# A change to a kernel

A Trainium2 kernel in Tile for eight cores. Each change is traced through the code before it is run; then its result is given, and at the end why.

## The inputs

From the reference program:

~~~python
D_MODEL = 1024
BATCH = 1
SEQ = 512
DEPTH = 1
N_META = 16
CHUNK = 64
N_PAD = CHUNK - N_META
GLA_HEADS = 4
GLA_DK = 128
GLA_DV = 256
GLA_KEY = GLA_HEADS * GLA_DK
GLA_VAL = GLA_HEADS * GLA_DV
GATE_RANK = 16
GATE_TAU = 16.0
SSM_WIDTH = D_MODEL
SSM_GROUP = 16
SSM_GROUPS = SSM_WIDTH // SSM_GROUP
SSM_STATE = 64
D_FF = 4 * D_MODEL
EPS = 1e-6
Q_END = GLA_KEY
K_END = Q_END + GLA_KEY
V_END = K_END + GLA_VAL
R_END = V_END + GLA_VAL
A_END = R_END + GATE_RANK
U_END = A_END + SSM_WIDTH
G1_END = U_END + D_MODEL
IN_WIDTH = G1_END + D_MODEL
kernel_name = "hybrid_gla_s5_gated_block"
~~~

The reference program's inputs, by name, type and shape, before any split over the cores:

~~~text
x: bfloat16 [1, 512, 1024]
meta_tokens: bfloat16 [16, 1024]
g_mix_pre: bfloat16 [1, 1024]
w_in: bfloat16 [1, 1024, 6160]
w_gate_up: bfloat16 [1, 16, 512]
b_gate: bfloat16 [1, 512]
gla_norm_g: bfloat16 [1, 4, 256]
w_o_gla: bfloat16 [1, 1024, 1024]
a_re: bfloat16 [1, 64, 64]
a_im: bfloat16 [1, 64, 64]
log_step: bfloat16 [1, 64]
b_re: bfloat16 [1, 64, 64, 16]
b_im: bfloat16 [1, 64, 64, 16]
c_re: bfloat16 [1, 64, 16, 64]
c_im: bfloat16 [1, 64, 16, 64]
d_skip: bfloat16 [1, 1024]
w_glu: bfloat16 [1, 1024, 2048]
b_glu: bfloat16 [1, 2048]
w_out: bfloat16 [1, 1024, 1024]
g_mix_post: bfloat16 [1, 1024]
g_ffn_pre: bfloat16 [1, 1024]
w_ff1: bfloat16 [1, 1024, 4096]
w_ff2: bfloat16 [1, 4096, 1024]
g_ffn_post: bfloat16 [1, 1024]
~~~

## The kernel

This version passes the check below. Parts that the changes do not touch are left out, as marked.

~~~python
import math
import concourse.bass as bass
from concourse import mybir
from concourse.libnrt import PhysicalAddress, get_dma_mask_from_physical, logical_to_physical_core_id
P = 128
GROUPS = [list(range(8))]
ALL = ("core_a", "core_b", "hbm")
PAIR = ("core_a", "core_b")
def input_shard_spec():
    return {
        "x": (None, ALL, None),
        "w_gate_up": (None, None, PAIR),
        "b_gate": (None, PAIR),
        "gla_norm_g": (None, PAIR, "hbm"),
        "a_re": (None, ALL, None),
        "a_im": (None, ALL, None),
        "log_step": (None, ALL),
        "b_re": (None, ALL, None, None),
        "b_im": (None, ALL, None, None),
        "c_re": (None, ALL, None, None),
        "c_im": (None, ALL, None, None),
        "d_skip": (None, ALL),
# ... lines 23 to 25 left out
def kernel(tc, ins, outs):
    nc = tc.nc
    bf = mybir.dt.bfloat16
    f32 = mybir.dt.float32
    u16 = mybir.dt.uint16
    A = mybir.AluOpType
    AF = mybir.ActivationFunctionType
    X = mybir.AxisListType.X
    out = outs[0]
    V, S, G, T, SP = nc.vector, nc.scalar, nc.gpsimd, nc.tensor, nc.sync
    EPS = 1e-6
    TWO_PI = 2.0 * math.pi * (1.0 - 2.0e-7)
    MAGIC = 12582912.0
    def pos(s):
        return 2 * s if s < 4 else 15 - 2 * s
    with tc.sbuf_pool(name="sb", bufs=1) as pool, tc.psum_pool(name="ps", bufs=8) as pp:
        cnt = [0]
        def sb(shape, dt, name, tag=None):
            return pool.tile(shape, dt, name=name, tag=tag or name)
        def ps(shape=(P, 512), dt=f32, name=None):
            cnt[0] += 1
            return pp.tile(list(shape), dt, name=name or f"ps{cnt[0]}", tag="bank")
# ... lines 48 to 50 left out
        def after(inst, dep, why):
            tc.add_manual_dep(inst.ins, dep.ins.name,
                              mybir.DependencyInfo(mybir.DependencyClass.Sync, mybir.DependencyReason.DATA), reason=why)
        xT = sb([P, 4, 8, 2, 64], bf, "xT")
        xTf = [xT[:, q].rearrange("p r k t -> p r (k t)") for q in range(4)]
        ga = sb([P, 8, 512], bf, "ga")
        orr = sb([P, 8, 2, 64], bf, "orr")
# ... lines 58 to 64 left out
        S.dma_start(out=xo[64:80], in_=ins["meta_tokens"][:, :])
# ... lines 66 to 71 left out
        S.dma_start(out=prm[8:16].rearrange("g (f n) -> g f n", f=2), in_=ins["a_im"][0].unsqueeze(1).broadcast_to([8, 2, 64]))
        S.dma_start(out=prm[0:8].rearrange("g (f n) -> g f n", f=2), in_=ins["a_re"][0].unsqueeze(1).broadcast_to([8, 2, 64]))
        S.dma_start(out=prm[16:24].rearrange("g (s h) -> g s h", s=8), in_=ins["d_skip"][0].rearrange("(g h) -> g h", h=16).unsqueeze(1).broadcast_to([8, 8, 16]))
        ident = sb([P, P], bf, "ident")
        V.memset(ident[:], 0.0)
        G.affine_select(out=ident[:], in_=ident[:], pattern=[[-1, P]], compare_op=A.not_equal, fill=1.0, base=0, channel_multiplier=1)
        ls = sb([P, 8], bf, "ls")
        G.dma_start(out=ls[:], in_=ins["log_step"][0:1, :].broadcast_to([P, 8]))
# ... lines 80 to 87 left out
        G.dma_start(out=bgr[:], in_=ins["b_gate"][0:1, :])
        G.dma_start(out=prm2[16:17], in_=ins["gla_norm_g"][0])
        idp = sb([P, 8, 16], bf, "idp")
        for s_ in range(8):
            G.tensor_copy(idp[:, s_, :], ident[:, 16 * pos(s_):16 * pos(s_) + 16])
        def wload(name, start, n):
            t = sb([P, 8, n], bf, name)
            return t, SP.dma_start(out=t[:], in_=ins["w_in"][0, :, bass.ds(start, n)].rearrange("(k p) n -> p k n", p=P))
# ... lines 96 to 116 left out
        V.memset(sg[64:128], 1.0)
        nsg = sb([P, 2], f32, "nsg")
        for hf in range(2):
            for i, c in enumerate((1.0, TWO_PI)):
                V.memset(nsg[64 * hf:64 * hf + 64, i:i + 1], c * (1 - 2 * hf))
        rst = sb([P, 528], bf, "rst")
        V.memset(rst[:], 1.0)
        V.memset(rst[:, 0:1], 0.0)
        V.memset(rst[:, 16:528].rearrange("p (c t) -> p c t", t=64)[:, :, 0:1], 0.0)
        maskf = sb([P, 64], f32, "maskf")
        V.memset(maskf[:], 1.0)
# ... lines 128 to 134 left out
        mask = sb([P, 4, 64], u16, "mask")
        sq = sb([80, 1024], bf, "sq")
        ssx = sb([80, 2], f32, "ssx")
        S.activation(sq[:, 0:512], xo[:, 0:512], AF.Square, accum_out=ssx[:, 0:1])
        V.scalar_tensor_tensor(out=sq[:, 512:1024], in0=xo[:, 512:1024], scalar=1.0 / 1024, in1=xo[:, 512:1024], op0=A.mult, op1=A.mult, accum_out=ssx[:, 1:2])
        V.tensor_scalar(ssx[:, 1:2], ssx[:, 1:2], EPS, None, op0=A.add)
        V.memset(bbpad[:], 0.0)
        S.activation(ssx[:, 0:1], ssx[:, 0:1], AF.Ln, scale=1.0 / 1024, bias=ssx[:, 1:2])
        S.activation(ssx[:, 0:1], ssx[:, 0:1], AF.Exp, scale=-0.5)
        xn = sb([80, 1024], bf, "xn", "sq")
        ppm = ps((P, 32), bf)
        T.transpose(ppm[:], prm[:], ident[0:32, 0:32])
        prt = sb([P, 32], f32, "prt")
        ar, ai, dd, gpre = prt[:, 0:8], prt[:, 8:16], prt[:, 16:24], prt[:, 24:32]
        V.tensor_copy(prt[:], ppm[:])
        pxr = ps((P, 8, 64), bf)
        for k in range(8):
            T.transpose(pxr[:, k, :], xo[0:64, k * P:(k + 1) * P], ident[0:64, 0:64])
        xrT = sb([P, 8, 64], bf, "xrT")
        pw = ps()
        pt = [ps((P, 2, 80), bf) for q in range(4)]
        xs_ = sb([P, 8, 64], bf, "xs_")
        xTm = sb([P, 8, 16], bf, "xTm")
        for hf in range(2):
            V.tensor_scalar(xn[:, 512 * hf:512 * hf + 512], xo[:, 512 * hf:512 * hf + 512], ssx[:, 0:1], None, op0=A.mult)
            for q in (2 * hf, 2 * hf + 1):
                for j in range(2):
                    k = 2 * q + j
                    T.transpose(pt[q][:, j, :], xn[:, k * P:(k + 1) * P], ident[0:80, 0:80])
        def proj(w, n0=0, n=P):
            a_ = ps((n, 512))
            for k in range(8):
                T.matmul(a_[:], lhsT=w[:, k, n0:n0 + n], rhs=xT[:, k // 2, :, k % 2, :], start=(k == 0), stop=(k == 7))
            return a_
        def projm(w, n=P):
            a_ = ps((n, 16))
            for k in range(8):
                T.matmul(a_[:], lhsT=w[:, k, 0:n], rhs=xTm[:, k, :], start=(k == 0), stop=(k == 7))
            return a_
        def gather(dst, src, i):
            ca.remote_dma_broadcast_einops(dst, src, remote_sem=ca.sems[i], repeat="R p f -> S p R f")
            ca.wait_inc(ca.sems[i], 16, acquire=[dst])
        def a2a(dst, src, i):
            ca.remote_dma_broadcast_einops(dst, src, remote_sem=ca.sems[i], rearrange="R p S f -> S p R f")
            ca.wait_inc(ca.sems[i], 16, acquire=[dst])
# ... lines 180 to 184 left out
        V.tensor_copy(wa[:, :, 1, :], wa[:, :, 0, :])
        V.tensor_copy(ipad[:, :, 112:128], ident[:].rearrange("p (g h) -> p g h", h=16))
        for hf, (n1, n2) in enumerate((("b_re", "b_im"), ("b_im", "b_re"))):
            r = slice(hf * 64, hf * 64 + 64)
# ... lines 189 to 192 left out
        wv, _ = wload("wv", pid * 128 + 1024, 128)
        wr, _ = wload("wr", pid * 128 + 2048, 128)
        SP.dma_start(out=prm2[0:8], in_=ins["g_mix_post"][0].rearrange("(k p) -> k p", p=P))
        SP.dma_start(out=prm2[8:16], in_=ins["g_ffn_pre"][0].rearrange("(k p) -> k p", p=P))
# ... lines 197 to 219 left out
        prev = []
        def run_loads(n, dep=None):
            for i in range(n):
                o_, i_ = big.pop(0)
                d = SP.dma_start(out=o_, in_=i_)
                if i == 0 and dep is not None:
                    after(d, dep, "exchange first")
                prev.append(d)
                if len(prev) > 2:
                    after(d, prev[-3], "pace weight loads")
        run_loads(4)
        ddg = sb([P, 8, P], bf, "ddg")
        G.tensor_tensor(out=ddg[:], in0=idp[:].rearrange("p t h -> p (t h)").unsqueeze(1).broadcast_to([P, 8, P]), in1=dd.unsqueeze(2).broadcast_to([P, 8, P]), op=A.mult)
        dt_ = sb([P, 8], f32, "dt_")
        S.activation(dt_[:], ls[:], AF.Exp)
        S.copy(xrT[:], pxr[:])
        x1 = sb([P, 8], f32, "adt")
        V.tensor_tensor(out=x1[:], in0=ar, in1=dt_[:], op=A.mult)
        th = sb([P, 8], f32, "th")
        V.scalar_tensor_tensor(out=th[:], in0=ai, scalar=1.0 / (2 * math.pi), in1=dt_[:], op0=A.mult, op1=A.mult)
        magx = sb([P, 8, 17], f32, "magx")
        V.tensor_tensor(out=magx[:], in0=idx[:, 0:17].unsqueeze(1).broadcast_to([P, 8, 17]),
                        in1=x1[:].unsqueeze(2).broadcast_to([P, 8, 17]), op=A.mult)
        S.activation(magx[:], magx[:], AF.Exp)
        S.preload_act_table_set("silu_and_others")
        def frac(dst, src, tmp):
            V.tensor_scalar(tmp, src, MAGIC, -MAGIC, op0=A.add, op1=A.add)
            V.tensor_tensor(out=dst, in0=src, in1=tmp, op=A.subtract)
        t8a = sb([P, 8], f32, "t8a")
        frac(th[:], th[:], t8a[:])
        ang = sb([P, 8, 17], f32, "ang")
        angt = sb([P, 8, 17], f32, "angt")
        th8 = sb([P, 8], f32, "th8")
        V.tensor_scalar(th8[:], th[:], 8.0, None, op0=A.mult)
        V.tensor_tensor(out=ang[:], in0=idx[:, 0:17].unsqueeze(1).broadcast_to([P, 8, 17]),
                        in1=th[:].unsqueeze(2).broadcast_to([P, 8, 17]), op=A.mult)
        V.tensor_scalar(t8a[:], th8[:], MAGIC, -MAGIC, op0=A.add, op1=A.add)
        V.tensor_scalar(angt[:], ang[:], MAGIC, -MAGIC, op0=A.add, op1=A.add)
        V.tensor_tensor(out=th8[:], in0=th8[:], in1=t8a[:], op=A.subtract)
        V.tensor_tensor(out=ang[:], in0=ang[:], in1=angt[:], op=A.subtract)
        V.scalar_tensor_tensor(out=angt[:], in0=ang[:], scalar=-1.0, in1=ang[:], op0=A.mult, op1=A.max)
        sin1 = sb([P, 8, 17], f32, "sin1")
        cos1 = sb([P, 8, 17], f32, "cos1")
        S.activation(sin1[:], ang[:], AF.Sin, scale=TWO_PI)
        S.activation(cos1[:], angt[:], AF.Sin, scale=-TWO_PI, bias=hpi[:])
        ang2 = sb([P, 8, 67], f32, "ang2")
        ang2t = sb([P, 8, 67], f32, "ang2t")
        G.tensor_tensor(out=ang2[:], in0=idx[:, 17:84].unsqueeze(1).broadcast_to([P, 8, 67]),
                        in1=th8[:].unsqueeze(2).broadcast_to([P, 8, 67]), op=A.mult)
        d0 = sb([P, 8, 66], f32, "d0")
        G.tensor_copy(d0[:], magx[:, :, 8:9].broadcast_to([P, 8, 66]))
        G.memset(d0[:, :, 0:1], 0.0)
        for q in range(4):
            V.tensor_tensor(out=xTm[:, 2 * q:2 * q + 2], in0=pt[q][:, :, 64:80], in1=gpre[:, 2 * q:2 * q + 2].unsqueeze(2).broadcast_to([P, 2, 16]), op=A.mult)
        sq2 = sb([P, 2, 8], f32, "sq2")
        ari = prt[:, 0:16].rearrange("p (a g) -> p a g", a=2)
        V.tensor_tensor(out=sq2[:], in0=ari, in1=ari, op=A.mult)
        den = sb([P, 8], f32, "den")
        V.tensor_tensor(out=den[:], in0=sq2[:, 0], in1=sq2[:, 1], op=A.add)
        V.reciprocal(den[:], den[:])
        V.tensor_scalar(ang2t[:], ang2[:], MAGIC, -MAGIC, op0=A.add, op1=A.add)
        V.tensor_tensor(out=ang2[:], in0=ang2[:], in1=ang2t[:], op=A.subtract)
        mq = sb([P, 2, 2, 8], f32, "mq")
        V.tensor_tensor(out=mq[:, 0], in0=ari, in1=den[:].unsqueeze(1).broadcast_to([P, 2, 8]), op=A.mult)
        V.tensor_scalar(mq[:, 1, 0], mq[:, 0, 1], sg[:], -1.0, op0=A.mult, op1=A.mult)
        V.tensor_scalar(mq[:, 1, 1], mq[:, 0, 0], sg[:], None, op0=A.mult)
        V.scalar_tensor_tensor(out=ang2t[:], in0=ang2[:], scalar=-1.0, in1=ang2[:], op0=A.mult, op1=A.max)
        sint = sb([P, 8, 67], f32, "sint")
        cost = sb([P, 8, 67], f32, "cost")
        S.activation(sint[:], ang2[:], AF.Sin, scale=nsg[:, 1:2])
        S.activation(cost[:], ang2t[:], AF.Sin, scale=-TWO_PI, bias=hpi[:])
        G.tensor_copy(cld[:, 1, 0, :], cld[:, 0, 1, :])
        G.tensor_copy(cld[:, 1, 1, :], cld[:, 0, 0, :])
        G.tensor_scalar(wgu[:], wgu[:], -0.5, None, op0=A.mult)
        G.tensor_scalar(bgr[:], bgr[:], -1.0, None, op0=A.mult)
        ppm2 = ps((P, 19), bf)
        pc = ps((P, 2, P), bf)
        for i in range(6):
            T.matmul(pw[:], lhsT=ones[:], rhs=rst[:, 0:512], start=True, stop=True)
        pal, pu, pk = ps(), ps(), ps()
        pmm = ps((P, 3, 16))
        def alow(dst, k, r):
            a = 32 * (k % 4)
            T.matmul(dst[a:a + 32], lhsT=wa[:, k].rearrange("p a b -> p (a b)"), rhs=r, start=(k < 4), stop=(k >= 4), skip_group_check=True)
        for q in range(4):
            for w, a_ in ((wu, pu), (wk, pk)):
                for k in (2 * q, 2 * q + 1):
                    T.matmul(a_[:], lhsT=w[:, k, :], rhs=xT[:, q, :, k % 2, :], start=(k == 0), stop=(k == 7))
            if q == 2:
                T.transpose(pc[:, 0, :], cld[:, 0].rearrange("p a b -> p (a b)"), ident[:])
                T.transpose(pc[:, 1, :], cld[:, 1].rearrange("p a b -> p (a b)"), ident[:])
            if q == 0:
                for i, w in ((1, wu), (2, wk)):
                    for k in range(8):
                        T.matmul(pmm[:, i], lhsT=w[:, k, :], rhs=xTm[:, k, :], start=(k == 0), stop=(k == 7))
        uall = sb([P, 528], bf, "uall")
        S.copy(uall[:, 0:16], pmm[:, 1])
        S.copy(uall[:, 16:528], pu[:])
        pr = sb([P, 8, 17], f32, "pr")
        pi = sb([P, 8, 17], f32, "pi")
        V.tensor_tensor(out=pr[:], in0=magx[:], in1=cos1[:], op=A.mult)
        V.tensor_tensor(out=pi[:], in0=magx[:], in1=sin1[:], op=A.mult)
        prb_ = sb([P, 8, 17], bf, "prb_")
        pis = sb([P, 8, 17], bf, "pis")
        V.tensor_copy(prb_[:], pr[:])
        V.tensor_scalar(pis[:], pi[:], sg[:], None, op0=A.mult)
        prx = sb([P, 8, 8, 16], bf, "prx")
        pix = sb([P, 8, 8, 16], bf, "pix")
        S.copy(prx[:], prb_[:, :, 9:17].unsqueeze(3).broadcast_to([P, 8, 8, 16]))
        G.tensor_copy(pix[:], pis[:, :, 9:17].unsqueeze(3).broadcast_to([P, 8, 8, 16]))
        for k in range(8):
            alow(pmm[:, 0], k, xTm[:, k, :])
        for k in range(8):
            alow(pal, k, xT[:, k // 2, :, k % 2, :])
        al = sb([P, 528], bf, "al")
        km = sb([P, 16], bf, "km")
        S.copy(al[:, 0:16], pmm[:, 0])
        S.copy(al[:, 16:528], pal[:])
        S.copy(km[:], pmm[:, 2])
        u2 = sb([P, 8, 66], bf, "u2")
        pu2 = [ps((P, 2, 66)) for i in range(4)]
        for g2 in range(2):
            for s_ in range(8):
                o_ = 112 - 16 * pos(s_)
                for i in range(4):
                    r_ = slice(32 * i, 32 * i + 32)
                    T.matmul(pu2[i][:, g2, :], lhsT=ipad[r_, 2 * i + g2, o_:o_ + P], rhs=uall[r_, s_::8], start=(s_ == 0), stop=(s_ == 7))
        pg, pgm = ps(), ps((P, 16))
        T.matmul(pgm[:], lhsT=bgr[:], rhs=ones[0:1, 0:16], start=True, stop=False)
        T.matmul(pgm[:], lhsT=wgu[:], rhs=al[:, 0:16], start=False, stop=True)
        T.matmul(pg[:], lhsT=bgr[:], rhs=ones[0:1, :].unsqueeze(1).broadcast_to([1, 4, P]), start=True, stop=False)
        T.matmul(pg[:], lhsT=wgu[:], rhs=al[:, 16:528], start=False, stop=True)
        T.transpose(ppm2[:], prm2[:], ident[0:19, 0:19])
        pvt = proj(wv)
        zz = sb([P, 2, 8], f32, "zz")
        V.tensor_scalar(zz[:, 0], pr[:, :, 1], -1.0, None, op0=A.add)
        V.tensor_copy(zz[:, 1], pi[:, :, 1])
        pib = sb([P, 8, 9], bf, "pib")
        prs = sb([P, 8, 9], bf, "prs")
        for i in range(4):
            S.copy(u2[:, 2 * i:2 * i + 2, :], pu2[i][:])
        lg = sb([P, 528], f32, "lg")
        S.activation(lg[:, 0:16], pgm[:], AF.Abs)
        S.activation(lg[:, 16:528], pg[:], AF.Abs)
        S.preload_act_table_set("natural_log_exp_and_others")
        G.tensor_copy(pib[:], pi[:, :, 0:9])
        V.tensor_scalar(prs[:], pr[:, :, 0:9], sg[:], -1.0, op0=A.mult, op1=A.mult)
        V.tensor_tensor(out=mq[:], in0=mq[:], in1=zz[:].unsqueeze(1).broadcast_to([P, 2, 2, 8]), op=A.mult)
        fri = sb([P, 2, 8], f32, "fri")
        V.tensor_tensor(out=fri[:], in0=mq[:, :, 0], in1=mq[:, :, 1], op=A.add)
        def b4a(t, n):
            return t.unsqueeze(3).broadcast_to([P, 8, n, 16])
        def b4b(t, n):
            return t.unsqueeze(2).broadcast_to([P, 8, n, 16])
        cst = sb([P, 2, 8, 16], bf, "cst")
        V.tensor_copy(cst[:].rearrange("p a g h -> p (a g h)"), pc[:].rearrange("p a b -> p (a b)"))
        w1 = sb([P, 8, 9, 16], bf, "w1")
        w2 = sb([P, 8, 9, 16], bf, "w2")
        ew = epad[:].rearrange("p g (t h) -> p g t h", h=16)
        G.tensor_tensor(out=w1[:], in0=b4a(prs[:], 9), in1=b4b(cst[:, 0], 9), op=A.mult)
        c2 = sb([P, 8, 8, 16], bf, "c2")
        w3 = sb([P, 8, 8, 16], bf, "w3")
        w4 = sb([P, 8, 8, 16], bf, "w4")
        G.tensor_tensor(out=w3[:], in0=b4a(pis[:, :, 1:9], 8), in1=b4b(cst[:, 0], 8), op=A.mult)
        G.tensor_tensor(out=w4[:], in0=b4a(prb_[:, :, 1:9], 8), in1=b4b(cst[:, 1], 8), op=A.mult)
        mn = sb([P, 528], f32, "mn")
        S.activation(lg[:], lg[:], AF.Exp, scale=-1.0)
        S.activation(lg[:], lg[:], AF.Ln, bias=onesf[:])
        bbst = sb([P, 8, 16], bf, "bbst")
        bbsw = sb([P, 8, 16], bf, "bbsw")
        t16 = sb([P, 2, 2, 8, 16], f32, "t16")
        V.tensor_tensor(out=t16[:, 0], in0=bb2[:], in1=fri[:, 0].unsqueeze(1).unsqueeze(3).broadcast_to([P, 2, 8, 16]), op=A.mult)
        V.tensor_tensor(out=t16[:, 1], in0=bb2[:], in1=fri[:, 1].unsqueeze(1).unsqueeze(3).broadcast_to([P, 2, 8, 16]), op=A.mult)
        V.tensor_tensor(out=bbst[:], in0=t16[:, 0, 0], in1=t16[:, 1, 1], op=A.add)
        V.tensor_tensor(out=bbsw[:], in0=t16[:, 0, 1], in1=t16[:, 1, 0], op=A.subtract)
        bl = sb([P, 8, 8, 16], bf, "bl")
        w5 = sb([P, 8, 8, 16], bf, "w5")
        w6 = sb([P, 8, 8, 16], bf, "w6")
        V.tensor_tensor(out=w5[:], in0=prx[:], in1=b4b(bbst[:], 8), op=A.mult)
        V.tensor_tensor(out=w6[:], in0=pix[:], in1=b4b(bbsw[:], 8), op=A.mult)
        V.tensor_tensor(out=bl[:], in0=w5[:], in1=w6[:], op=A.add)
        V.tensor_copy(bbpad[:, :, 16:32], bbst[:])
        prt2 = sb([P, 19], f32, "prt2")
        V.tensor_copy(prt2[:], ppm2[:])
        gpost, gfpre, gn = prt2[:, 0:8], prt2[:, 8:16], prt2[:, 16:17]
        bga, bgb = prt2[:, 17:18], prt2[:, 18:19]
        nbg = sb([P, 1], f32, "nbg")
        V.tensor_scalar(nbg[:], bgb, -1.0, None, op0=A.mult)
        gnh = sb([P, 1], f32, "gnh")
        V.tensor_scalar(gnh[:], gn, 0.5, None, op0=A.mult)
        V.tensor_tensor(out=w2[:], in0=b4a(pib[:], 9), in1=b4b(cst[:, 1], 9), op=A.mult)
        vT = sb([P, 512], bf, "vT", "sq")
        S.copy(vT[:], pvt[:])
        pb = ps((P, 8, P), bf)
        for g in range(8):
            T.transpose(pb[:, g, :], bl[:, g].rearrange("p s h -> p (s h)"), ident[:])
        bm = sb([P, 8, P], bf, "bm")
        S.copy(bm[:], pb[:])
        prr = proj(wr)
        V.scalar_tensor_tensor(out=mn[:, 0:16], in0=pgm[:], scalar=0.0, in1=lg[:, 0:16], op0=A.max, op1=A.add)
        V.scalar_tensor_tensor(out=mn[:, 16:528], in0=pg[:], scalar=0.0, in1=lg[:, 16:528], op0=A.max, op1=A.add)
        bc = sb([P, 528], f32, "bc")
        V.tensor_tensor_scan(out=bc[:], data0=rst[:], data1=mn[:], initial=0.0, op0=A.mult, op1=A.add)
        bcm = bc[:, 16:528].rearrange("p (c t) -> p c t", t=64)
        df = sb([P, 528], f32, "df")
        V.tensor_tensor(out=df[:, 0:16], in0=bc[:, 0:16], in1=bc[:, 15:16].broadcast_to([P, 16]), op=A.subtract)
        V.tensor_tensor(out=df[:, 16:528].rearrange("p (c t) -> p c t", t=64), in0=bcm, in1=bcm[:, :, 32:33].broadcast_to([P, 8, 64]), op=A.subtract)
        G.tensor_tensor(out=ew, in0=w1[:], in1=w2[:], op=A.subtract)
        cs = sb([P, 9], f32, "cs")
        cst_ = sb([P, 8], f32, "cst_")
        G.tensor_tensor(out=cst_[:], in0=bcm[:, :, 63], in1=bcm[:, :, 32], op=A.subtract)
        G.tensor_tensor(out=cs[:, 0:7], in0=cst_[:, 0:7], in1=bcm[:, 1:8, 32], op=A.add)
        G.tensor_copy(cs[:, 7:8], bcm[:, 0, 32:33])
        G.tensor_tensor(out=c2[:], in0=w3[:], in1=w4[:], op=A.subtract)
        cosb = sb([P, 8, 64], bf, "cosb")
        sinb = sb([P, 8, 64], bf, "sinb")
        S.copy(cosb[:], cost[:, :, 1:65])
        S.activation(sinb[:], sint[:, :, 1:65], AF.Copy, scale=nsg[:, 0:1])
        pvpm = ps((16, P))
        for k in range(8):
            T.matmul(pvpm[:], lhsT=xTm[:, k, :], rhs=wv[:, k, :], start=(k == 0), stop=(k == 7))
        pvp = ps((P, 4, P), bf)
        for m in range(4):
            T.transpose(pvp[:, m, :], vT[:, m * P:(m + 1) * P], ident[:])
        vvm = sb([16, P], bf, "vvm")
        S.copy(vvm[:], pvpm[:])
        vv = sb([P, 4, P], bf, "vv")
        S.copy(vv[:], pvp[:])
        pvl = []
        for gh in range(2):
            pv = ps((P, 4, 66))
            pvs = ps((P, 4, 66))
            for g in range(4 * gh, 4 * gh + 4):
                T.matmul(pv[:, g % 4, :], lhsT=bm[:, g, :], rhs=u2[:, g, :], start=True, stop=True)
            for g in range(4 * gh, 4 * gh + 4):
                for hf in range(2):
                    T.matmul(pvs[64 * hf:64 * hf + 64, g % 4, :], lhsT=bm[:, g, 64 - 64 * hf:128 - 64 * hf], rhs=u2[:, g, :], start=True, stop=True)
            pvl.append((pv, pvs))
        rot = sb([P, 8, 66], bf, "rot")
        rt = sb([P, 8, 66], bf, "rt")
        for gh in range(2):
            g4 = slice(4 * gh, 4 * gh + 4)
            V.tensor_tensor(out=rot[:, g4], in0=pvl[gh][0][:], in1=cost[:, g4, 0:66], op=A.mult)
            V.tensor_tensor(out=rt[:, g4], in0=pvl[gh][1][:], in1=sint[:, g4, 0:66], op=A.mult)
        ek = sb([P, 528], f32, "ek")
        eq = sb([P, 512], f32, "eq", "k0")
        S.activation(ek[:], df[:], AF.Exp, scale=1.0 / 16)
        S.activation(eq[:], df[:, 16:528], AF.Exp, scale=-1.0 / 16)
        S.activation(cs[:, 0:8], cs[:, 0:8], AF.Exp, scale=-1.0 / 16)
        tm = sb([P, 8, P], bf, "tm")
        def tmat(gh):
            ptt = ps((P, 4, P))
            T.matmul(ptt[:].rearrange("p a b -> p (a b)"), lhsT=ident[:], rhs=ddg[:, 4 * gh:4 * gh + 4, :].rearrange("p a b -> p (a b)"), start=True, stop=False, skip_group_check=True)
            for g in range(4 * gh, 4 * gh + 4):
                for b, order in ((0, (0, 1, 2, 3)), (1, (3, 2, 1, 0))):
                    for a in order:
                        s_ = 7 - a if b else a
                        T.matmul(ptt[32 * a:32 * a + 32, g % 4, 16 * s_:], lhsT=bbpad[:, g, 16 - 16 * b:48 - 16 * b], rhs=epad[:, g, 0:P - 16 * s_],
                                 start=False, stop=(g % 4 == 3 and b == 1), skip_group_check=True)
            S.copy(tm[:, 4 * gh:4 * gh + 4, :], ptt[:])
        tmat(0)
        tmat(1)
        S.preload_act_table_set("gelu_apprx_tanh_and_others")
        pq = proj(wq)
        kTm = sb([P, 16], bf, "kTm")
        kT = sb([P, 512], bf, "kT")
        qT = sb([P, 512], bf, "qT")
        V.tensor_tensor(out=rot[:], in0=rot[:], in1=rt[:], op=A.add)
        ww = sb([P, 8, 66], bf, "ww")
        V.tensor_tensor_scan(out=ww[:].rearrange("p g c -> p (g c)"), data0=d0[:].rearrange("p g c -> p (g c)"),
                             data1=rot[:].rearrange("p g c -> p (g c)"), initial=0.0, op0=A.mult, op1=A.add)
        wc = sb([P, 8, 64], bf, "wc")
        wsn = sb([P, 8, 64], bf, "wsn")
        V.tensor_tensor(out=wc[:], in0=ww[:, :, 1:65], in1=cosb[:], op=A.mult)
        V.tensor_tensor(out=wsn[:], in0=ww[:, :, 1:65], in1=sinb[:], op=A.mult)
        V.tensor_tensor(out=kTm[:], in0=km[:], in1=ek[:, 0:16], op=A.mult)
        V.tensor_tensor(out=kT[:], in0=pk[:], in1=ek[:, 16:528], op=A.mult)
        V.scalar_tensor_tensor(out=qT[:], in0=pq[:], scalar=128.0 ** -0.5, in1=eq[:], op0=A.mult, op1=A.mult)
        for hf in range(2):
            G.affine_select(out=maskf[hf * 64:hf * 64 + 64], in_=maskf[hf * 64:hf * 64 + 64], pattern=[[1, 64]],
                            compare_op=A.is_ge, fill=0.0, base=0, channel_multiplier=-1)
        G.memset(sel[:], 0.0)
        G.tensor_copy(mask[:], maskf[:].unsqueeze(1).broadcast_to([P, 4, 64]))
        py = ps((P, 4, P))
        for g in range(8):
            o_ = py[(g // 4) * 64:(g // 4) * 64 + 64, g % 4, :]
            T.matmul(o_, lhsT=u2[:, g, 2:66], rhs=tm[:, g, :], start=True, stop=False)
            T.matmul(o_, lhsT=wc[:, g, :], rhs=epad[:, g, 16:144], start=False, stop=False)
            T.matmul(o_, lhsT=wsn[:, g, :], rhs=c2[:, g].rearrange("p t h -> p (t h)"), start=False, stop=True)
        yg = sb([P, 8, 4, 16], bf, "yg")
        S.activation(yg[:].rearrange("p t g h -> p g t h"), py[:].rearrange("p g (t h) -> p g t h", h=16), AF.Gelu_apprx_tanh)
        pkt = ps((P, 5, P), bf)
        for m in range(4):
            T.transpose(pkt[:, m, :], kT[:, m * P:(m + 1) * P], ident[:])
        T.transpose(pkt[0:16, 4, :], kTm[:], ident[:])
        kt = sb([P, 4, P], bf, "kt", "wk")
        ktm = sb([16, P], bf, "ktm")
# ... lines 517 to 519 left out
        for k in range(0, 1):
            T.matmul(pzg[:], lhsT=wzg[:, k, :], rhs=xT[:, k // 2, :, k % 2, :], start=(k == 0), stop=(k == 7))
        pyt = ps((P, 8, 64))
        for t in range(8):
            for g2 in range(2):
                h_ = slice(g2 * 64, g2 * 64 + 64)
                T.matmul(pyt[h_, t, :], lhsT=yg[h_, t].rearrange("p g h -> p (g h)"), rhs=ident[h_, h_], start=True, stop=True)
        gs = sb([P, 512], bf, "gs")
        evg = V.tensor_copy(gs[:].rearrange("p (c t) -> p t c", t=8), pyt[:])
        gather(ga[:], gs[:], 1)
        run_loads(2, evg)
        sil = sb([P, 512], f32, "sil", "k1")
        stb = sb([P, 8, P], bf, "stb", "ang2")
        ps0 = ps((P, P))
        T.matmul(ps0[:], lhsT=ktm[:], rhs=vvm[:], start=True, stop=True)
# ... lines 535 to 549 left out
        for k in range(1, 8):
            T.matmul(pzg[:], lhsT=wzg[:, k, :], rhs=xT[:, k // 2, :, k % 2, :], start=(k == 0), stop=(k == 7))
        S.activation(stb[:, 0, :], ps0[:], AF.Copy, scale=cs[:, 7:8])
        S.activation(sil[:], prr[:], AF.Tanh, scale=0.5)
        csr = cs[:, 0:8].rearrange("p (c two) -> p two c", two=2)
        for par in range(2):
# ... lines 556 to 558 left out
        for c in range(7):
            V.scalar_tensor_tensor(out=stb[:, c + 1, :], in0=stb[:, c, :], scalar=cs[:, c:c + 1], in1=stt[:, c, :], op0=A.mult, op1=A.add)
        V.scalar_tensor_tensor(out=sil[:], in0=sil[:], scalar=1.0, in1=prr[:], op0=A.add, op1=A.mult)
        tzg = sb([P, 512], f32, "tzg", "k2")
        zs_ = sb([P, 512], bf, "zs_")
        S.activation(tzg[:], pzg[:], AF.Tanh, scale=0.5)
        S.preload_act_table_set("natural_log_exp_and_others")
        V.tensor_scalar(zs_[:], tzg[:], 1.0, None, op0=A.add)
        a2a(zr_[:], zs_[:].rearrange("p (s t) -> p s t", t=64), 3)
        tb = sb([P, 512], f32, "tb", "k0")
        tzs = sb([P, 512], f32, "tzs", "mn")
        gph = sb([P, 8, 64], f32, "gph", "ang2t")
        V.tensor_scalar(gph[:], gpost.unsqueeze(2).broadcast_to([P, 8, 64]), 0.5, None, op0=A.mult)
        pzs = proj(wzs)
        hv = [slice(0, 256), slice(256, 512)]
        for h_ in hv:
            S.activation(tzs[:, h_], pzs[:, h_], AF.Exp, scale=-1.0)
        po = [ps((P, 4, 64)) for i in range(2)]
        for m in range(4):
# ... lines 578 to 592 left out
        for hf in (1, 0):
            c4 = slice(4 * hf, 4 * hf + 4)
            V.scalar_tensor_tensor(out=om[:, c4, 0, :], in0=sil[:, hf * 256:hf * 256 + 256].rearrange("p (s t) -> p s t", t=64), scalar=gnh[:],
                                   in1=po[hf][:], op0=A.mult, op1=A.mult)
        evo = S.copy(om[:, :, 1, :], pss[:].rearrange("p (s t) -> p s t", t=64))
        for h_ in hv:
            S.activation(tzs[:, h_], tzs[:, h_], AF.Ln, bias=onesf[:])
# ... lines 600 to 604 left out
        for h_ in hv:
            S.activation(tb[:, h_], pB[:, h_], AF.Exp, scale=-1.0, bias=nbg[:])
            S.activation(tb[:, h_], tb[:, h_], AF.Ln, bias=onesf[:])
        so = sb([P, 4, 64], f32, "so")
        V.tensor_tensor(out=so[:], in0=orr[:, 0::2, 1, :], in1=orr[:, 1::2, 1, :], op=A.add)
        S.activation(so[:], so[:], AF.Ln, scale=1.0 / 256, bias=epst[:])
        for h_ in hv:
            V.tensor_tensor(out=tb[:, h_], in0=tzs[:, h_], in1=tb[:, h_], op=A.add)
        ys = sb([P, 512], bf, "ys")
        ro = sb([P, 4, 64], bf, "ro")
        S.activation(ro[:], so[:], AF.Exp, scale=-0.5)
        for h_ in hv:
            S.activation(tb[:, h_], tb[:, h_], AF.Exp, scale=-1.0, bias=ln2[:])
        on = sb([P, 4, 2, 64], bf, "on", "w4")
        V.tensor_tensor(out=on[:], in0=orr[:, :, 0, :].rearrange("p (h w) t -> p h w t", w=2),
                        in1=ro[:].unsqueeze(2).broadcast_to([P, 4, 2, 64]), op=A.mult)
        for h_ in hv:
            evy = V.scalar_tensor_tensor(out=ys[:, h_], in0=pA[:, h_], scalar=bga, in1=tb[:, h_], op0=A.add, op1=A.mult)
        a2a(yr[:], ys[:].rearrange("p (s t) -> p s t", t=64), 4)
        run_loads(3, evy)
        c_a.__exit__(None, None, None)
        pw1 = ps()
        for i in range(3):
            T.matmul(pw1[:], lhsT=ident[:], rhs=wo[:, 0, 0:512], start=True, stop=True)
        m1 = sb([P, 8, 64], f32, "m1", "lg")
        mx = sb([P, 8, 64], bf, "mx", "w3")
        for hf in range(2):
            pY = ps((P, 4, 64))
# ... lines 633 to 637 left out
            V.tensor_tensor(out=m1[:, j4], in0=zr_[:, j4], in1=pY[:], op=A.mult)
            V.tensor_tensor(out=mx[:, j4], in0=m1[:, j4], in1=yr[:, j4], op=A.add)
        identf = sb([P, P], f32, "identf")
        V.tensor_copy(identf[:], ident[:])
        j16 = sb([P, 16], f32, "j16")
        V.tensor_reduce(out=j16[:], in_=identf[:].rearrange("p (r j) -> p j r", j=16), axis=X, op=A.add)
        for q in range(4):
            V.tensor_copy(sel[:, q, q::4], j16[:])
        t32 = sb([P, 32], f32, "t32")
        V.tensor_reduce(out=t32[:], in_=identf[:].rearrange("p (t q) -> p t q", q=4), axis=X, op=A.add)
        pairm = sb([P, 32, 4], f32, "pairm")
        V.tensor_copy(pairm[:], t32[:].unsqueeze(2).broadcast_to([P, 32, 4]))
        ha4 = sb([P, 4, 8, 2, 64], bf, "ha4", "xT")
        ha = [ha4[:, i] for i in range(4)]
        haf = [t.rearrange("p r j t -> p r (j t)") for t in ha]
        rp = [sb([P, 1024], bf, f"rp{m}", t) for m, t in enumerate(("wglu0", "wglu1", "wr"))]
        rp3 = [sb([P, 512], bf, f"rp3{i}", t) for i, t in enumerate(("wv", "wzs"))]
        wof = wo[:].rearrange("p k n -> p (k n)")
# ... lines 656 to 660 left out
        for k4 in range(2):
            for j in range(8):
                for k in range(4 * k4, 4 * k4 + 4):
                    T.matmul(pM[j // 4][:, j % 4, :], lhsT=wout[:, k, j * P:(j + 1) * P], rhs=mx[:, k, :], start=(k == 0 and j % 4 == 0), stop=(k == 7), skip_group_check=True)
        sqt = sb([P, 8, 64], bf, "sqt", "w1")
        pMg = sb([P, 8, 64], f32, "pMg", "df")
        pS = ps((P, 64))
        for hf in range(2):
# ... lines 669 to 675 left out
        rsm = sb([P, 64], f32, "rsm")
        S.activation(rsm[:], pS[:], AF.Ln, scale=0.25 / 1024, bias=epst[:])
        S.activation(rsm[:], rsm[:], AF.Exp, scale=-0.5)
        for k in range(4, 8):
            S.activation(wf1[:, k, :], wf1[:, k, :], AF.Copy, scale=gfpre[:, k:k + 1])
        hT = sb([P, 8, 64], bf, "hT", "w2")
        for q in range(4):
            j2 = slice(2 * q, 2 * q + 2)
            V.tensor_tensor(out=pMg[:, j2], in0=pMg[:, j2], in1=rsm[:].unsqueeze(1).broadcast_to([P, 2, 64]), op=A.mult)
            evh = V.tensor_tensor(out=hT[:, j2], in0=pMg[:, j2], in1=xrT[:, j2], op=A.add)
            cb.remote_dma_broadcast_einops(haf[q], hT[:, j2].rearrange("p j t -> p (j t)"), remote_sem=cb.sems[q], repeat="R p f -> S p R f")
        for q in range(4):
# ... lines 688 to 695 left out
        pH = [ps((64, 512)) for i in range(2)]
        def own(q):
            for j in (2 * q, 2 * q + 1):
                T.matmul(pH[j // 4][:, (j % 4) * P:(j % 4 + 1) * P], lhsT=hT[:, j, :], rhs=ident[:], start=True, stop=True)
        for q, n in ((0, 2), (1, 1), (2, 1)):
            for i in range(n):
                T.matmul(pw2[:], lhsT=ident[:], rhs=wf1[:, 0, :], start=True, stop=True)
            own(q)
        act = sb([P, 4, 4, 8, 16], bf, "act")
        rl = [sb([P, 512], bf, f"rl{i}", f"k{i + 1}") for i in range(2)]
        pfs = [ps() for f in range(4)]
        def ff1(f, q):
            for j in range(2):
                T.matmul(pfs[f][:], lhsT=wf1[:, 2 * q + j, f * P:(f + 1) * P], rhs=ha[q][:, :, j, :], start=(q == 0 and j == 0), stop=(q == 3 and j == 1))
# ... lines 710 to 712 left out
        hnat = sb([64, 1024], bf, "hnat", "w6")
        S.copy(hnat[:, 0:512], pH[0][:])
        V.tensor_copy(hnat[:, 512:1024], pH[1][:])
        hscr = nc.dram_tensor("hscr", [64, 1024], bf, kind="Internal")
        SP.dma_start(out=hscr[:, :], in_=hnat[:])
        hrow = [sb([n, 256], bf, f"hrow{i}", t) for i, (n, t) in enumerate(zip(parts, ("ek", "bc", "eq_")))]
        for i in range(3):
            t0 = (0, 32, 48)[i]
# ... lines 721 to 740 left out
        of = [sb([n, 256], f32, f"of{i}", t) for i, (n, t) in enumerate(zip(parts, ("rot", "rt", "d0")))]
        ob = [sb([n, 256], bf, f"ob{i}", t) for i, (n, t) in enumerate(zip(parts, ("cosb", "sinb", "gs")))]
        rsf = [sb([n, 2], f32, f"rsf{i}") for i, n in enumerate(parts)]
        r2 = sb([P, 3, 3], f32, "r2")
        def ff2(m):
            cols = ((0, 512), (512, 256), (768, 256)) if m == 3 else ((0, 512), (512, 512))
            acc = [ps((P, dn)) for d0_, dn in cols]
            def mm(i, f):
                d0_, dn = cols[i]
                T.matmul(acc[i][:], lhsT=act[:, f, m].rearrange("p s j -> p (s j)"), rhs=wf2[f // 2][:, f % 2, d0_:d0_ + dn], start=(f == 0), stop=(f == 3))
# ... lines 751 to 770 left out
            else:
                finish(0)
                cb.wait_inc(cb.sems[7], 16, acquire=[rp3[0][:]])
                cb.wait_inc(cb.sems[11], 16, acquire=[rp3[1][:]])
        def total(i):
            n = parts[i]
            pF[i] = ps((n, 256))
            ms = ((0, 1), (2,), (3,))[i]
            for q in range(4):
                for a, m in enumerate(ms):
                    T.matmul(pF[i][64 * a:64 * a + 64], lhsT=sel[:, q, :], rhs=rp[m][:, q * 256:(q + 1) * 256] if m < 3 else rp3[q // 2][:, q % 2 * 256:q % 2 * 256 + 256],
                             start=(q == 0), stop=(q == 3), skip_group_check=True)
            S.activation(sqo[i][:], pF[i][:], AF.Square, accum_out=rsf[i][:, 1:2])
            V.tensor_tensor(out=of[i][:], in0=pF[i][:], in1=gfpost[0:n], op=A.mult)
        def scale(i):
            n = parts[i]
            pSS = ps((n, 1))
            T.matmul(pSS[:], lhsT=pair[0:n, 0:n], rhs=rsf[i][:, 1:2], start=True, stop=True)
            S.activation(rsf[i][:, 0:1], pSS[:], AF.Ln, scale=r2[0:n, 1, i:i + 1], bias=epst[0:n])
            S.activation(rsf[i][:, 0:1], rsf[i][:, 0:1], AF.Exp, scale=-0.5, bias=r2[0:n, 2, i:i + 1])
        def finish(i):
            V.scalar_tensor_tensor(out=ob[i][:], in0=of[i][:], scalar=rsf[i][:, 0:1], in1=hrow[i][:], op0=A.mult, op1=A.add)
        ff2(0)
# ... lines 794 to 799 left out
        V.scalar_tensor_tensor(out=r2[:, 1], in0=r2[:, 0], scalar=1.0 / 1024, in1=r2[:, 0], op0=A.mult, op1=A.mult)
# ... lines 801 to 808 left out
        for arm in tc.SwitchCoreId([mybir.EngineType.Pool, mybir.EngineType.SP, mybir.EngineType.Activation]):
# ... lines 810 to 816 left out
            else:
                n = 0
                for r in range(1, 8):
                    src = logical_to_physical_core_id(arm.logical + r, arm.node_id_4)
                    n += bin(get_dma_mask_from_physical(src, dst)).count("1")
                def rows(i):
                    t0 = (0, 32, 48)[i] * 1024
                    return of_[:, t0:t0 + parts[i] * 256].rearrange("r (p f) -> p r f", f=256)
# ... lines 825 to 834 left out
~~~

## The check

Each version is built for the chip and then run in the instruction-level simulator with its race detector on. The run must end, and the outputs must be finite and agree with the reference within bounds. A version can fail by a data race, a semaphore race, a deadlock, NaN or inf, wrong values, a read of memory that it has not written, or a refusal by the build. The simulator fills memory that was never written with NaN and refuses most reads of bytes that still belong to an earlier tile. Tile gives a tile its slot at its first write; tiles of one tag take their slots in the order in which the code first writes them, while other ready work may be reordered; a deadlock over slots is found when the kernel is built.

## Change 1, to the kernel above

~~~diff
--- before.py
+++ after.py
@@ -279,11 +279,11 @@
         V.reciprocal(den[:], den[:])
         V.tensor_scalar(ang2t[:], ang2[:], MAGIC, -MAGIC, op0=A.add, op1=A.add)
         V.tensor_tensor(out=ang2[:], in0=ang2[:], in1=ang2t[:], op=A.subtract)
+        V.scalar_tensor_tensor(out=ang2t[:], in0=ang2[:], scalar=-1.0, in1=ang2[:], op0=A.mult, op1=A.max)
         mq = sb([P, 2, 2, 8], f32, "mq")
         V.tensor_tensor(out=mq[:, 0], in0=ari, in1=den[:].unsqueeze(1).broadcast_to([P, 2, 8]), op=A.mult)
         V.tensor_scalar(mq[:, 1, 0], mq[:, 0, 1], sg[:], -1.0, op0=A.mult, op1=A.mult)
         V.tensor_scalar(mq[:, 1, 1], mq[:, 0, 0], sg[:], None, op0=A.mult)
-        V.scalar_tensor_tensor(out=ang2t[:], in0=ang2[:], scalar=-1.0, in1=ang2[:], op0=A.mult, op1=A.max)
         sint = sb([P, 8, 67], f32, "sint")
         cost = sb([P, 8, 67], f32, "cost")
         S.activation(sint[:], ang2[:], AF.Sin, scale=nsg[:, 1:2])
@@ -312,6 +312,8 @@
                 for i, w in ((1, wu), (2, wk)):
                     for k in range(8):
                         T.matmul(pmm[:, i], lhsT=w[:, k, :], rhs=xTm[:, k, :], start=(k == 0), stop=(k == 7))
+                for k in range(8):
+                    alow(pmm[:, 0], k, xTm[:, k, :])
         uall = sb([P, 528], bf, "uall")
         S.copy(uall[:, 0:16], pmm[:, 1])
         S.copy(uall[:, 16:528], pu[:])
@@ -327,8 +329,6 @@
         pix = sb([P, 8, 8, 16], bf, "pix")
         S.copy(prx[:], prb_[:, :, 9:17].unsqueeze(3).broadcast_to([P, 8, 8, 16]))
         G.tensor_copy(pix[:], pis[:, :, 9:17].unsqueeze(3).broadcast_to([P, 8, 8, 16]))
-        for k in range(8):
-            alow(pmm[:, 0], k, xTm[:, k, :])
         for k in range(8):
             alow(pal, k, xT[:, k // 2, :, k % 2, :])
         al = sb([P, 528], bf, "al")
@@ -380,8 +380,6 @@
         c2 = sb([P, 8, 8, 16], bf, "c2")
         w3 = sb([P, 8, 8, 16], bf, "w3")
         w4 = sb([P, 8, 8, 16], bf, "w4")
-        G.tensor_tensor(out=w3[:], in0=b4a(pis[:, :, 1:9], 8), in1=b4b(cst[:, 0], 8), op=A.mult)
-        G.tensor_tensor(out=w4[:], in0=b4a(prb_[:, :, 1:9], 8), in1=b4b(cst[:, 1], 8), op=A.mult)
         mn = sb([P, 528], f32, "mn")
         S.activation(lg[:], lg[:], AF.Exp, scale=-1.0)
         S.activation(lg[:], lg[:], AF.Ln, bias=onesf[:])
@@ -395,10 +393,35 @@
         bl = sb([P, 8, 8, 16], bf, "bl")
         w5 = sb([P, 8, 8, 16], bf, "w5")
         w6 = sb([P, 8, 8, 16], bf, "w6")
+        V.tensor_tensor(out=w2[:], in0=b4a(pib[:], 9), in1=b4b(cst[:, 1], 9), op=A.mult)
+        G.tensor_tensor(out=ew, in0=w1[:], in1=w2[:], op=A.subtract)
+        G.tensor_tensor(out=w3[:], in0=b4a(pis[:, :, 1:9], 8), in1=b4b(cst[:, 0], 8), op=A.mult)
         V.tensor_tensor(out=w5[:], in0=prx[:], in1=b4b(bbst[:], 8), op=A.mult)
         V.tensor_tensor(out=w6[:], in0=pix[:], in1=b4b(bbsw[:], 8), op=A.mult)
         V.tensor_tensor(out=bl[:], in0=w5[:], in1=w6[:], op=A.add)
         V.tensor_copy(bbpad[:, :, 16:32], bbst[:])
+        vT = sb([P, 512], bf, "vT", "sq")
+        S.copy(vT[:], pvt[:])
+        prr = ps()
+        def rmm(k):
+            T.matmul(prr[:], lhsT=wr[:, k, :], rhs=xT[:, k // 2, :, k % 2, :], start=(k == 0), stop=(k == 7))
+        for k in range(4):
+            rmm(k)
+        pb = ps((P, 8, P), bf)
+        for g in range(8):
+            T.transpose(pb[:, g, :], bl[:, g].rearrange("p s h -> p (s h)"), ident[:])
+        bm = sb([P, 8, P], bf, "bm")
+        S.copy(bm[:], pb[:])
+        for k in range(4, 8):
+            rmm(k)
+        V.scalar_tensor_tensor(out=mn[:, 0:16], in0=pgm[:], scalar=0.0, in1=lg[:, 0:16], op0=A.max, op1=A.add)
+        V.scalar_tensor_tensor(out=mn[:, 16:528], in0=pg[:], scalar=0.0, in1=lg[:, 16:528], op0=A.max, op1=A.add)
+        bc = sb([P, 528], f32, "bc")
+        V.tensor_tensor_scan(out=bc[:], data0=rst[:], data1=mn[:], initial=0.0, op0=A.mult, op1=A.add)
+        bcm = bc[:, 16:528].rearrange("p (c t) -> p c t", t=64)
+        df = sb([P, 528], f32, "df")
+        V.tensor_tensor(out=df[:, 0:16], in0=bc[:, 0:16], in1=bc[:, 15:16].broadcast_to([P, 16]), op=A.subtract)
+        V.tensor_tensor(out=df[:, 16:528].rearrange("p (c t) -> p c t", t=64), in0=bcm, in1=bcm[:, :, 32:33].broadcast_to([P, 8, 64]), op=A.subtract)
         prt2 = sb([P, 19], f32, "prt2")
         V.tensor_copy(prt2[:], ppm2[:])
         gpost, gfpre, gn = prt2[:, 0:8], prt2[:, 8:16], prt2[:, 16:17]
@@ -407,34 +430,15 @@
         V.tensor_scalar(nbg[:], bgb, -1.0, None, op0=A.mult)
         gnh = sb([P, 1], f32, "gnh")
         V.tensor_scalar(gnh[:], gn, 0.5, None, op0=A.mult)
-        V.tensor_tensor(out=w2[:], in0=b4a(pib[:], 9), in1=b4b(cst[:, 1], 9), op=A.mult)
-        vT = sb([P, 512], bf, "vT", "sq")
-        S.copy(vT[:], pvt[:])
-        pb = ps((P, 8, P), bf)
-        for g in range(8):
-            T.transpose(pb[:, g, :], bl[:, g].rearrange("p s h -> p (s h)"), ident[:])
-        bm = sb([P, 8, P], bf, "bm")
-        S.copy(bm[:], pb[:])
-        prr = proj(wr)
-        V.scalar_tensor_tensor(out=mn[:, 0:16], in0=pgm[:], scalar=0.0, in1=lg[:, 0:16], op0=A.max, op1=A.add)
-        V.scalar_tensor_tensor(out=mn[:, 16:528], in0=pg[:], scalar=0.0, in1=lg[:, 16:528], op0=A.max, op1=A.add)
-        bc = sb([P, 528], f32, "bc")
-        V.tensor_tensor_scan(out=bc[:], data0=rst[:], data1=mn[:], initial=0.0, op0=A.mult, op1=A.add)
-        bcm = bc[:, 16:528].rearrange("p (c t) -> p c t", t=64)
-        df = sb([P, 528], f32, "df")
-        V.tensor_tensor(out=df[:, 0:16], in0=bc[:, 0:16], in1=bc[:, 15:16].broadcast_to([P, 16]), op=A.subtract)
-        V.tensor_tensor(out=df[:, 16:528].rearrange("p (c t) -> p c t", t=64), in0=bcm, in1=bcm[:, :, 32:33].broadcast_to([P, 8, 64]), op=A.subtract)
-        G.tensor_tensor(out=ew, in0=w1[:], in1=w2[:], op=A.subtract)
         cs = sb([P, 9], f32, "cs")
         cst_ = sb([P, 8], f32, "cst_")
         G.tensor_tensor(out=cst_[:], in0=bcm[:, :, 63], in1=bcm[:, :, 32], op=A.subtract)
         G.tensor_tensor(out=cs[:, 0:7], in0=cst_[:, 0:7], in1=bcm[:, 1:8, 32], op=A.add)
         G.tensor_copy(cs[:, 7:8], bcm[:, 0, 32:33])
+        G.tensor_tensor(out=w4[:], in0=b4a(prb_[:, :, 1:9], 8), in1=b4b(cst[:, 1], 8), op=A.mult)
         G.tensor_tensor(out=c2[:], in0=w3[:], in1=w4[:], op=A.subtract)
         cosb = sb([P, 8, 64], bf, "cosb")
         sinb = sb([P, 8, 64], bf, "sinb")
-        S.copy(cosb[:], cost[:, :, 1:65])
-        S.activation(sinb[:], sint[:, :, 1:65], AF.Copy, scale=nsg[:, 0:1])
         pvpm = ps((16, P))
         for k in range(8):
             T.matmul(pvpm[:], lhsT=xTm[:, k, :], rhs=wv[:, k, :], start=(k == 0), stop=(k == 7))
@@ -466,6 +470,8 @@
         S.activation(ek[:], df[:], AF.Exp, scale=1.0 / 16)
         S.activation(eq[:], df[:, 16:528], AF.Exp, scale=-1.0 / 16)
         S.activation(cs[:, 0:8], cs[:, 0:8], AF.Exp, scale=-1.0 / 16)
+        S.copy(cosb[:], cost[:, :, 1:65])
+        S.activation(sinb[:], sint[:, :, 1:65], AF.Copy, scale=nsg[:, 0:1])
         tm = sb([P, 8, P], bf, "tm")
         def tmat(gh):
             ptt = ps((P, 4, P))
~~~

### Trace

1. The hunks, in order.
 - a: the second write of `ang2t` moves above the `mq` lines (VectorE).
 - b, c: `alow(pmm[:, 0], ...)` moves from after the q loop into `if q == 0`; tile `pmm`, PE order.
 - d: `w3` and `w4` leave their place on GpSimd.
 - e: `w2`, `ew` and `w3` come before `w5`; `vT`, `pb`, `bm`, the `mn` pair, the scan and `df` come before `prt2`; `prr` becomes `ps()` filled by `rmm`, four matmuls on each side of `pb`.
 - f: the old copies of those lines go; `w4` lands before `c2`; `cosb` and `sinb` leave.
 - g: `cosb` and `sinb` return after the `cs` Exp (ScalarE).

2. Hunk a. Is `ang2` final when `ang2t` takes its absolute value? `op=A.subtract` into `ang2` stands directly above the moved line, and that subtraction is the last reader of the old `ang2t`. The `mq` lines touch neither tile. The same-engine RAW and WAR are tracked accesses, for which Tile makes the semaphores. Closed.

3. Hunks b, c, data. `alow` reads `wa` and `xTm`. `V.tensor_copy(wa[:, :, 1, :], wa[:, :, 0, :])` is traced far earlier, and `xTm` is written in the four-trip loop before the q loop; the matmuls for `pmm[:, 1]` and `pmm[:, 2]` in the same branch already read `xTm`.

4. Hunks b, c, written-bits. In one bank, i=1 opens with start at k=0 and stops at k=7; i=2 does the same; then `alow` runs. k=0 writes partitions 0-31 with start, k=1 32-63, k=2 64-95, k=3 96-127; k=4 to 7 return to those quadrants without start and add. The Trainium skill's PSUM page says `first_mm` clears bits over the bank for the quadrants written, not data. So k=1 cannot disturb k=0's sum, and k=4 finds its bits set.

5. Does clearing the bits of columns 1 and 2 hurt a reader? Both groups have received k=7 and take no further addition. Their data stays readable by ScalarE. `S.copy(uall[:, 0:16], pmm[:, 1])` now follows `alow`, as `S.copy(km[:], pmm[:, 2])` always did. PE and ScalarE on that bank are serialized by Tile within the tensor. No wrong value follows.

6. Bank order. First writes: `pu`, `pk`, `pmm`, `pc`, `pal`, four `pu2`, `pgm`, `pg`, `ppm2`, `pvt`, then now `prr`, `pb` (formerly `pb`, `prr`). Could this deadlock on 8 slots? When `pb` is written the possible long holders are `pk`, `pgm`, `pg`, `ppm2`, `pvt`, `prr`: six, with `pb` seven. `pu`, `pmm`, `pal`, `pu2` and `pc` end with copies to `uall`, `al`, `km`, `u2` and `cst`, all traced earlier and none waiting on `prr` or `pb`.

7. `ppm2` now lives until `prt2` is copied, behind the scan and `df`. Those need `pgm`, `pg`, `lg` and `rst` only. So VectorE reaches the copy without any later bank; `pvpm` would be the eighth even if `ppm2` were still held and `pvt` had not been freed. With `pvt` and `bm`'s copy done there is more room. Before the four `pv`/`pvs` banks, every release but those of `pk` and `prr` is already reachable, and these two with the four make six. Closed.

8. `rmm`: k=0 starts, k=7 stops, same operands as `proj(wr)`. The eight `pb` transposes between k=3 and k=4 write another tile, hence another bank, so `prr`'s bits survive. Later readers of `prr` (Tanh, `sil`) keep the name.

9. GpSimd/VectorE cycle? GpSimd: `pib`, `w1`, `ew` (waits for `w2`), `w3`, `cst_` (waits for the scan), `w4`, `c2`. VectorE: `cst`, `bbst`, `w2` (needs `pib`), `w5`, `w6` (needs the earlier `pix`), `bl`, `mn`, scan. VectorE awaits only `pib` and `pix`, both ahead of `ew`. No cycle.

10. Operands. `w3` and `w4` read SBUF `cst`, not `pc`; nothing on GpSimd touches PSUM. `c2` follows both writers. `ew` keeps its `w1` and `w2` writers, and `tmat` comes later. The tag `sq` still sees `sq`, `xn`, `vT`; tags `w2`, `w3`, `w4` gain their second tiles (`hT`, `mx`, `on`) much later.

11. Hunk g. `cost` and `sint` are still read by `rot`/`rt`, so nothing releases them sooner. `cosb` and `sinb` are written before `wc` and `wsn`. Copy needs no table switch: the skill's ScalarE page lists it in every set.

12. `gnh`, `nbg` and `gpost` have first readers at `om`, `tb` and `gph`, far below. No new tile adds SBUF. The riskiest access is `alow` into `pmm[:, 0]` before the column-1 and column-2 reads; it is closed by those groups' `stop=(k == 7)` ahead of it and by clears that leave data alone. A pass is expected.

Verdict before the run: it passes the check (chance of passing: 92 in 100).

### Result

The version passed the check.

## Why change 1 passed

A near version read memory that it had not written, or went out of bounds:

~~~text
concourse.bass_interp.WorkerFailure: Worker process crashed during simulation: 1 (exit code 1), 2 (exit code 1), 3 (exit code 1), 4 (exit code 1), 5 (exit code 1), 6 (exit code 1), 7 (exit code 1), 8 (exit code 1)
Worker 1 raised RuntimeError: Attempt to read data for sbuf tensor w2_523 (id: 95) accessed memory that's uninitialized
(The other workers' errors are in this exception's `raised`, and on stderr.)
~~~

From that version to this one:

~~~diff
--- before.py
+++ after.py
@@ -378,9 +378,7 @@
         ew = epad[:].rearrange("p g (t h) -> p g t h", h=16)
         G.tensor_tensor(out=w1[:], in0=b4a(prs[:], 9), in1=b4b(cst[:, 0], 9), op=A.mult)
-        G.tensor_tensor(out=ew, in0=w1[:], in1=w2[:], op=A.subtract)
         c2 = sb([P, 8, 8, 16], bf, "c2")
         w3 = sb([P, 8, 8, 16], bf, "w3")
         w4 = sb([P, 8, 8, 16], bf, "w4")
-        G.tensor_tensor(out=w3[:], in0=b4a(pis[:, :, 1:9], 8), in1=b4b(cst[:, 0], 8), op=A.mult)
         mn = sb([P, 528], f32, "mn")
         S.activation(lg[:], lg[:], AF.Exp, scale=-1.0)
@@ -397,4 +395,6 @@
         w6 = sb([P, 8, 8, 16], bf, "w6")
         V.tensor_tensor(out=w2[:], in0=b4a(pib[:], 9), in1=b4b(cst[:, 1], 9), op=A.mult)
+        G.tensor_tensor(out=ew, in0=w1[:], in1=w2[:], op=A.subtract)
+        G.tensor_tensor(out=w3[:], in0=b4a(pis[:, :, 1:9], 8), in1=b4b(cst[:, 0], 8), op=A.mult)
         V.tensor_tensor(out=w5[:], in0=prx[:], in1=b4b(bbst[:], 8), op=A.mult)
         V.tensor_tensor(out=w6[:], in0=pix[:], in1=b4b(bbsw[:], 8), op=A.mult)
~~~

The place where it could most easily have broken is the order in which the code writes and reads `w2`. Tile takes its dependencies from the traced order, so a read traced before the only write has no writer to wait for.

In the near version `G.tensor_tensor(out=ew, in0=w1[:], in1=w2[:], op=A.subtract)` stands right after the `w1` product, ahead of `V.tensor_tensor(out=w2[:], ...)`. The message fits that exactly: a read of `w2_523` that is "uninitialized". It names the tile but not the instruction; the `ew` subtract is the only line between the `w2` tile call and its write that reads `w2`, so it is the one.

The passing version puts the `w2` product first and the `ew` subtract on the next line, so GpSimd waits for VectorE's write. The kernel before the change also had `w2` written before `ew`, further down. The diff moves `w3` as well, but its inputs `pis` and `cst` are already written at either place, so that move does not matter to the fault. The deciding rule, reads traced after their writer, comes from the code order and the message.

On a chip. No chip run of this version is shown, and a pass in the simulator leaves that open.

The trace in hindsight. The forecast was right. Step 9 comes closest to the deciding point: "`ew` (waits for `w2`)"; step 10 adds "`ew` keeps its `w1` and `w2` writers". Neither quotes the adjacent lines that fix the order, and step 12 names `alow` as the riskiest access instead; the near version failed at `w2`.

Step 6 gives its first writes in the right order, "`pu`, `pk`, `pmm`, `pc`, `pal`": `pc` comes at `q == 2` and `alow(pal, ...)` after the q loop. The list starts at `pu` and leaves out `pw`, `pt`, `pxr` and `ppm`, written earlier in the same tag; the build's acceptance settles the slot doubt. Step 7's count holds on the printed lines: `pk`, `pgm`, `pg`, `ppm2`, `pvt`, `prr` and `pb` are seven, and `pvpm` is the eighth. Whether `wa` was fully written rested partly on left-out lines.

To carry over. When a change moves a consumer between engines' lines in Tile code, find the line that writes each operand and check that it is traced before the moved read.
